# A change to a kernel

A Trainium2 kernel in raw Bass. Each change is traced through the code before it is run; then its result is given, and at the end why.

## The inputs

From the reference program:

~~~python
D_MODEL = 1024
BATCH = 1
SEQ = 256
DEPTH = 2
GRID_W = 64
CTX_LEN = 256
D_FF = ((8 * D_MODEL // 3 + 255) // 256) * 256
HALF_STEP = 0.5
N_MOD = 9
RMS_EPS = 1e-6
NEG_INF = -1e30
CONV_CH = D_MODEL // 4
CONV_K = 3
POOL_CH = D_MODEL // 4
POOL_WINDOWS = (2, 4, 8, 16)
POOL_GROUP = POOL_CH // 4
NA_HEAD_DIM = 64
NA_CH = D_MODEL // 2
NA_HEADS = NA_CH // NA_HEAD_DIM
NA_KH_MAX = 8
NA_KW = 16
NA_QC = 16
NA_KB = NA_QC + NA_KW - 1
D_MIX = CONV_CH + POOL_CH + NA_CH
OFF_B = CONV_CH
OFF_C = 2 * CONV_CH
OFF_P = 3 * CONV_CH
OFF_Q = 3 * CONV_CH + POOL_CH
OFF_K = OFF_Q + NA_CH
OFF_V = OFF_K + NA_CH
D_IN = OFF_V + NA_CH
HEAD_DIM = 64
SWA_Q_HEADS = 8
SWA_KV_HEADS = 2
SWA_WINDOW = 128
SB_HEADS = 8
SB_Q_BLOCK = 128
MOBA_HEADS = 8
MOBA_BLOCK = 256
MOBA_TOPK = 3
MOBA_Q_CHUNK = 16
BRANCH_WIDTH = 512
N_BRANCHES = 3
D_FF_2 = 2816
CONV_WIDTH = 3
ROPE_THETA = 10000.0
D_IN_2 = sum(IN_SIZES)
_drawn_inputs = setup_inputs
def setup_inputs(seed=0):
    out = dict(first_inputs(seed))
    for name, value in second_inputs(seed + 1).items():
        if name != "x":
            out[name + "_2"] = value
    return out
def setup_inputs(seed=0):
    import zlib
    import numpy as np
    out = dict(_drawn_inputs(seed))
    spreads = {}
    factors = {'b_mod': 2.696,
     'norm_g': 3.592,
     'rpb': 8.0,
     'norm_mix_2': 3.762,
     'sinks_2': 7.261,
     'norm_ffn_2': 2.798,
     'conv_b_2': 5.707,
     'norm_final_2': 2.822}
    for name, (base, spread) in spreads.items():
        noise = np.random.default_rng([zlib.crc32(name.encode()), seed]).standard_normal(out[name].shape)
        drawn = base * np.exp(spread * noise) if base else spread * noise
        out[name] = __import__('jax').numpy.asarray(drawn.astype(out[name].dtype))
    for name, factor in factors.items():
        out[name] = (out[name] * factor).astype(out[name].dtype)
    return out
~~~

## The kernel

This version passes the check below. Parts that the changes do not touch are left out, as marked.

~~~python
import concourse.bass as bass
from concourse import mybir
from contextlib import ExitStack
import numpy as np
F32 = mybir.dt.float32
F32R = mybir.dt.float32r
ALU = mybir.AluOpType
ACT = mybir.ActivationFunctionType
AX = mybir.AxisListType
P = 128
D = 1024
KD = D // P
S = 256
# ... lines 14 to 19 left out
HD = 64
SCALE = HD ** -0.5
N_IN = 20
# ... lines 23 to 29 left out
SLOTS = 4
# ... lines 31 to 33 left out
START_QUADS = 4
FIRST_QUADS = (2, 3, 0, 1)
LAYER_QUADS = 9 * D // QUAD
def constant_table():
# ... lines 38 to 68 left out
    at, cols = 0, {}
    for name, a in parts.items():
        cols[name] = (at, at + a.shape[1])
# ... lines 72 to 77 left out
        self.kind, self.n, self.k, self.width, self.source, self.start = kind, n, k, width, source, start
        self.more = more
        self.quads = more.get("quads", False)
        self.stride = 4
def build_program(nc, x, c, ctx, c_ctx, w_mod, b_mod, norm_g, ffn_w_in, ffn_w_out, w_in, conv_w, pool_w,
                  pool_scale, rpb, w_out, final_g, norm_mix_2, w_in_2, b_gate_2, sinks_2, w_branch_2,
                  w_out_2, norm_ffn_2, w_up_2, conv_w_2, conv_b_2, w_down_2, norm_final_2, consts, out):
    K = 1024
# ... lines 86 to 100 left out
    H_hi = fixed("H_hi", [P, KD, 512], F32R, region["h"])
    H_lo = fixed("H_lo", [P, KD, 512], F32R, region["h"] + 16 * K)
    G_hi = fixed("G_hi", [P, 8, 512], F32R, region["g"])
    G_lo = fixed("G_lo", [P, 8, 512], F32R, region["g"] + 16 * K)
    U = fixed("U", [P, N_IN, 512], F32, region["g"])
# ... lines 106 to 120 left out
    H2_hi = fixed("H2_hi", [P, KD, S], F32R, region["x"] + 32 * K)
    H2_lo = fixed("H2_lo", [P, KD, S], F32R, region["x"] + 40 * K)
    U2 = fixed("U2", [P, N_QKV, S], F32, region["g"])
    merged = fixed("merged", [P, KD, S], F32, region["g"] + 30 * K)
    T2 = fixed("T2", [P, KD, S], F32, region["g"] + 30 * K)
    T_half = [fixed("T_half0", [P, KD, S], F32, region["g"] + 32 * K), fixed("T_half1", [P, KD, S], F32, region["g"] + 8 * K)]
    XG_hi = fixed("XG_hi", [P, KD, S], F32R, region["mod"])
    XG_lo = fixed("XG_lo", [P, KD, S], F32R, region["mod"] + 8 * K)
# ... lines 129 to 134 left out
    raw = fixed("raw", [P, SLOTS, 1024], F32, region["raw"])
# ... lines 136 to 204 left out
    bank = [psum[:, b, :] for b in range(8)]
# ... lines 206 to 222 left out
    lo_done = sem("lo_done")
    acc_done = sem("acc_done")
    acc_free = sem("acc_free")
# ... lines 226 to 245 left out
    rstd_spread = sem("rstd_spread")
    xg_hi = sem("xg_hi")
    xg_lo = sem("xg_lo")
    gain_done = sem("gain_done")
    stat_mixed = sem("stat_mixed")
    rs_done = sem("rs_done")
    rs_copied = sem("rs_copied")
# ... lines 253 to 256 left out
    h_hi_done = sem("h_hi_done")
    h_lo_done = sem("h_lo_done")
# ... lines 259 to 297 left out
    merge_step = sem("merge_step")
# ... lines 299 to 305 left out
    quads = [START_QUADS]
# ... lines 307 to 309 left out
        ph = Phase(kind, n, k, width, source, units[0], **more)
        ph.g0 = hidden[0]
        ph.gm0 = hidden[0] - GLU_TILES
        ph.h0 = splits[0] - KD
# ... lines 314 to 317 left out
        if kind in ("glu", "conv_glu"):
# ... lines 319 to 347 left out
        nm = dict(kind=kind, r=n_norm[0], h0=splits[0], a0=affines[0], f0=shifts[0], x0=raws[0], rs0=rs_count[0],
                  sq0=sets["sq"], add0=sets["add"], set0=sets["set"], root0=sets["root"], half0=sets["half"], **more)
# ... lines 350 to 396 left out
    def ffn(width, w1, w2, seg, stats, conv_layer=None, quads_at=(), then_read={}):
        for third, tiles in enumerate(THIRDS):
            gemm("glu" if conv_layer is None else "conv_glu", 2 * tiles, KD, width,
                 pair_source(w1, third), pair=True, layer=conv_layer, third=third, quads=("glu", third) in quads_at)
            for read in then_read.get(third, ()):
                plan.append(("mod_read", read))
            gemm("residual", KD, tiles, width, plain_source(w2, 0, third * 8, tiles), seg=seg,
                 stats=stats and third == 2, moving="g", norm_next=n_norm[0], hidden_end=hidden[0],
                 quads=("residual", third) in quads_at)
# ... lines 406 to 425 left out
        width = S if last else 512
# ... lines 427 to 452 left out
        ffn(S, w_up_2[layer], w_down_2[layer], None, True, conv_layer=layer)
# ... lines 454 to 503 left out
        for pair in range(4):
# ... lines 505 to 543 left out
        for pair in range(4):
# ... lines 545 to 560 left out
    for kind, ph in plan:
# ... lines 562 to 612 left out
    for kind, ph in plan:
# ... lines 614 to 634 left out
        ph = at_["fill"]
# ... lines 636 to 684 left out
        if ph.kind in ("glu",) or (m == "h" and ph.more.get("dst") == "U"):
# ... lines 686 to 692 left out
    def _(sp):
# ... lines 694 to 705 left out
        def load(ph, i, u):
# ... lines 707 to 709 left out
            kk, cc = weights.shape[1], weights.shape[2]
            at_least(sp, lo_done, t - 3)
            sp.dma_start(raw[:, slot, 0:kk * cc].rearrange("p (k c) -> p k c", c=cc), weights).then_inc(raw_in[slot], 16)
# ... lines 713 to 716 left out
        for kind, ph in plan:
# ... lines 718 to 744 left out
    def _(act):
        def split_ahead(ph, u, i):
            t = ph.start + u + AHEAD + ph.stride * i
            slot = (ph.start + u + AHEAD) % SLOTS
            if isinstance(t, int) and t >= total:
                return
            act.wait_ge(raw_in[slot], 16 * ((ph.start + u + AHEAD) // SLOTS + 1) + 16 // SLOTS * ph.stride * i)
            at_least(act, acc_done, t - 3)
            act.activation(w_hi[:, slot, :], raw[:, slot, :], ACT.Copy).then_inc(hi_done, 1)
# ... lines 754 to 768 left out
        def first_split(t):
            act.wait_ge(raw_in[t], 16)
            act.activation(w_hi[:, t, :], raw[:, t, :], ACT.Copy).then_inc(hi_done, 1)
# ... lines 772 to 794 left out
        def high_half(nm, s, k):
            seg = nm["seg"]
            act.wait_ge(n_mul, nm["a0"] + KD * s + k + 1)
            act.activation(H_hi[:, k, s * S:s * S + S], nm["tile"][:, k, :], ACT.Identity,
                           bias=modv[:, seg, 0, k, s:s + 1]).then_inc(h_hi_done, 1)
        def residual_halves(ph):
# ... lines 801 to 807 left out
            split_ahead(ph, 1, 1)
            square_half(nm, 1, 4)
            split_ahead(ph, 2, 1)
            square_half(nm, 1, 5)
            high_half(nm, 0, 0)
            high_half(nm, 0, 1)
            split_ahead(ph, 3, 1)
            square_half(nm, 1, 6)
# ... lines 816 to 823 stand in the diff
            squares = k == "residual" and ph.more["stats"]
            def square_after(f):
                act.wait_ge(acc_free, ph.start + f + 1)
                src = X[:, f, 0:ph.width] if ph.more["seg"] is not None else X2[:, f, :]
                nm = ph.more.get("raw_split")
                square(ph.more["norm_next"], f, src, vec("final_g", f) if nm and nm["kind"] == "double" else None)
                if nm:
                    if nm["kind"] == "double":
                        act.wait_ge(gain_done, 1)
                    act.activation(XG_hi[:, f, :], src, ACT.Copy, scale=gain_of(nm, f)).then_inc(xg_hi, 1)
            width = ph.width
            if squares:
                act.activation(warm[:, ph.more["norm_next"]:ph.more["norm_next"] + 1], eps[:, 0:1], ACT.Sqrt)
# ... lines 837 to 843 stand in the diff
                    v = u
                    b = (ph.start + v) % 4
                    if k == "glu":
                        step_end = ph.start + ph.stride * (i + 1)
                        if v < 2:
                            act.wait_ge(acc_done, t + 1)
                            at_least(act, acc_free, step_end - ph.stride - 2 + 2 * v)
                            act.activation(sil[:, v, 0:width], bank[b][:, 0:width], ACT.Silu).then_inc(silu_done, 1)
                        else:
                            act.wait_ge(acc_free, step_end + 2 * (v - 3))
                            act.activation(G_hi[:, 2 * i + v - 2, 0:width], g32[:, v - 2, 0:width],
                                           ACT.Copy).then_inc(g_hi_done, 1)
                    elif k == "conv_glu":
# ... lines 857 to 865 left out
                        if first and "raw_first" in ph.more:
                            act.wait_ge(rs_done, ph.more["raw_first"]["rs0"] + u + 1)
                        else:
                            act.wait_ge(acc_done, t + 1)
                        if u < 2:
                            at_least(act, g_mul_done, g - GLU_TILES - 1)
                            dst = sil
                        else:
                            at_least(act, g_lo_done, g - 1)
                            dst = g32
# ... lines 876 to 891 stand in the diff
            else:
                repeat(act, n4, step)
            if left:
# ... lines 895 to 897 left out
            if k == "conv_glu":
                for e in range(2):
                    hidden_hi(ph, n4 - 1, e)
        def hidden_hi(ph, i, e):
            act.wait_ge(g_mul_done, ph.gm0 + 2 * i + e + 1)
            act.activation(G2_hi[:, 2 * i + e, :], g32[:, e, 0:S], ACT.Copy).then_inc(g_hi_done, 1)
# ... lines 904 to 906 left out
        def act_norm_stats(nm):
# ... lines 908 to 916 left out
            if "next" in nm:
                split_ahead(nm["next"], 0, 0)
# ... lines 919 to 924 left out
            ins.then_inc(rms_done, 1)
        def act_norm(nm):
            r, width = nm["r"], nm.get("width", S)
# ... lines 928 to 933 stand in the diff
                first_split(1)
                act.wait_ge(mod_ready, 1)
                for k in range(KD):
                    act.wait_ge(n_mul, nm["a0"] + k + 1)
                    for s in range(2):
                        ins = act.activation(H_hi[:, k, s * S:s * S + S], T1[:, k, s * S:s * S + S], ACT.Identity,
                                             bias=modv[:, 0, 0, k, s:s + 1])
                    ins.then_inc(h_hi_done, 1)
# ... lines 942 to 951 left out
            elif nm["kind"] in ("plain", "double"):
                for k in range(KD):
                    act.wait_ge(n_mul, nm["a0"] + k + 1)
                    act.activation(H2_hi[:, k, :], T2[:, k, :], ACT.Copy).then_inc(h_hi_done, 1)
# ... lines 956 to 968 left out
        def act_unit(at_, q, part, parts):
# ... lines 970 to 972 left out
            if part == parts - 1:
# ... lines 974 to 976 left out
                act.wait_ge(acc_done, ph.start + q + 1)
                if at_["block"] == 1:
                    act.activation(U[:, f, 0:width], src, ACT.Copy).then_inc(acc_free, 1)
                elif f < N_QKV:
                    act.activation(U2[:, f, :], src, ACT.Copy).then_inc(acc_free, 1)
# ... lines 982 to 984 left out
        def act_scores(j):
# ... lines 986 to 990 left out
            if what == "near":
                cols = [(0, 512, 0)]
            elif what == "ctx":
                cols = [(0, S, 0), (S, 512, 1)]
            else:
                cols = [(0, P, 0), (P, 384, 1)]
# ... lines 997 to 1005 left out
        def act_turn(j):
# ... lines 1007 to 1010 left out
            act.activation(probs_t[:, n % 2, :, 0:w], turn2[:, :, 0:w], ACT.Copy).then_inc(pt_copy, 1)
# ... lines 1012 to 1049 left out
        for kind, ph in plan:
# ... lines 1051 to 1061 left out
    def _(dve):
        def split_ahead(ph, u, i):
            t = ph.start + u + AHEAD + ph.stride * i
            slot = (ph.start + u + AHEAD) % SLOTS
            if isinstance(t, int) and t >= total:
                return
            dve.wait_ge(hi_done, t + 1)
            dve.tensor_tensor(w_lo[:, slot, :], raw[:, slot, :], w_hi[:, slot, :].bitcast(F32),
                              ALU.subtract).then_inc(lo_done, 1)
# ... lines 1071 to 1083 left out
        def dve_gains():
            dve.wait_ge(init_copy, n_row_tiles)
            dve.tensor_tensor(gain2[:, :], vec("final_g", 0, KD), vec("norm_mix", 0, KD), ALU.mult).then_inc(gain_done, 1)
# ... lines 1087 to 1090 left out
        def quad_sums(q, to=None):
            flat = modv[:, :, :, :, :].rearrange("p g a k s -> p (g a k s)")
            dst = flat[:, bass.ds(8 * (q if to is None else to), 8)].rearrange("p (u s) -> p u s", s=2)
            src = bank[7][:, :].rearrange("p (u j r) -> p u r j", j=4, r=32)[:, :, 0:2, :]
            dve.wait_ge(quad_turned, q + 1)
            dve.tensor_reduce(dst, src, AX.X, ALU.add).then_inc(quad_summed, 1)
        def first_split(t):
            dve.wait_ge(hi_done, t + 1)
            dve.tensor_tensor(w_lo[:, t, :], raw[:, t, :], w_hi[:, t, :].bitcast(F32), ALU.subtract).then_inc(lo_done, 1)
# ... lines 1100 to 1113 left out
        def first_norm(nm):
# ... lines 1115 to 1120 left out
            for k in range(KD):
# ... lines 1122 to 1124 left out
                for s in range(2):
                    cols = slice(s * S, s * S + S)
# ... lines 1127 to 1138 left out
            for k in range(KD):
                dve.wait_ge(h_hi_done, k + 1)
                for s in range(2):
                    cols = slice(s * S, s * S + S)
                    ins = dve.scalar_tensor_tensor(H_lo[:, k, cols], T1[:, k, cols], modv[:, 0, 0, k, s:s + 1],
                                                   H_hi[:, k, cols].bitcast(F32), ALU.add, ALU.subtract)
                ins.then_inc(h_lo_done, 1)
                if k == 2:
                    first_split(2)
        def dve_mod(seg, part):
# ... lines 1149 to 1151 left out
            dst = modv[:, seg, a0:a1, :, :].rearrange("p a k s -> p (a k) s")
# ... lines 1153 to 1168 left out
        def spread_raw(ph, u):
            nm = ph.more["raw_first"]
            o = bank[(ph.start + u) % 4][:, 0:S]
            dve.wait_ge(acc_done, ph.start + u + 1)
            dve.tensor_tensor(o, o, spread_copy[:, :], ALU.mult).then_inc(rs_done, 1)
        def raw_low(ph, f):
            nm = ph.more["raw_split"]
            src = X[:, f, 0:S] if nm["kind"] == "double" else X2[:, f, :]
            dve.wait_ge(xg_hi, nm["x0"] + f + 1)
            if nm["kind"] == "double":
                dve.wait_ge(gain_done, 1)
            dve.scalar_tensor_tensor(XG_lo[:, f, :], src, gain_of(nm, f), XG_hi[:, f, :].bitcast(F32), ALU.mult, ALU.subtract) \
               .then_inc(xg_lo, 1)
        def evict_half(ph, nm, s, u):
            f = 4 + u
            o, cols = bank[(ph.start + u) % 4], slice(s * S, s * S + S)
            if s == 0:
                dve.wait_ge(half_done, nm["half0"] + u + 1)
            else:
                dve.wait_ge(acc_done, ph.start + f + 1)
            dve.scalar_tensor_tensor(X[:, f, cols], o[:, cols], modv[:, ph.more["seg"], 2, f, s:s + 1], X[:, f, cols],
                                     ALU.mult, ALU.add).then_inc(half_free if s == 0 else acc_free, 1)
        def diag_half(nm, s):
            cols = slice(2 * s, 2 * s + 2)
            dve.wait_ge(rms_done, nm["set0"] + s + 1)
            dve.reciprocal(rstd_tok[:, cols], rstd_tok[:, cols]).then_inc(rstd_done, 1)
# ... lines 1195 to 1198 left out
        def scale_half(nm, s, k):
# ... lines 1200 to 1203 left out
            if s == 1:
                dve.wait_ge(h_lo_done, nm["h0"] + k + 1)
            dve.scalar_tensor_tensor(nm["tile"][:, k, :], X[:, k, s * S:s * S + S], modv[:, seg, 1, k, s:s + 1], STATS[s][:, 0:S],
                                     ALU.mult, ALU.mult).then_inc(n_mul, 1)
        def low_half(nm, s, k):
            cols = slice(s * S, s * S + S)
            dve.wait_ge(h_hi_done, nm["h0"] + KD * s + k + 1)
            dve.scalar_tensor_tensor(H_lo[:, k, cols], nm["tile"][:, k, :], modv[:, nm["seg"], 0, k, s:s + 1],
                                     H_hi[:, k, cols].bitcast(F32), ALU.add, ALU.subtract).then_inc(h_lo_done, 1)
        def residual_halves(ph):
            nm = ph.more["halves"]
            split_ahead(ph, 0, 1)
# ... lines 1216 to 1219 left out
            split_ahead(ph, 1, 1)
            evict_half(ph, nm, 1, 1)
            scale_half(nm, 0, 0)
            scale_half(nm, 0, 1)
            split_ahead(ph, 2, 1)
            evict_half(ph, nm, 1, 2)
# ... lines 1226 to 1241 stand in the diff
            if nm_first:
                dve.wait_ge(rs_copied, nm_first["x0"] // KD + 1)
            if k == "residual":
                dve.wait_ge(acc_free, ph.start)
                if m_of(ph) == "merged":
                    dve.wait_ge(final_mul, KD)
                if ph.more["seg"] is not None:
                    dve.wait_ge(mod_ready, 2 * ph.more["seg"] + 2)
# ... lines 1250 to 1260 stand in the diff
                    if k == "glu":
                        if v >= 2:
                            g = ph.g0 + 2 * i + v - 2
                            dve.wait_ge(acc_done, t + 1)
                            dve.wait_ge(silu_done, g + 1)
                            at_least(dve, g_lo_done, g - 1)
                            dve.tensor_tensor(g32[:, v - 2, 0:width], bank[b][:, 0:width], sil[:, v - 2, 0:width],
                                              ALU.mult).then_inc(acc_free, 2)
                    elif k == "conv_glu":
                        layer, third = ph.more["layer"], ph.more["third"]
                        f = (0 if u < 2 else FT) + third * 8 + 2 * i + u % 2
                        dst = (sil if u < 2 else g32)[:, u % 2, 0:S]
# ... lines 1273 to 1276 left out
                        dve.scalar_tensor_tensor(dst[:, 1:S], bank[b][:, 0:S - 1],
                                                 vec("conv_w_2", (layer * 3 + 1) * 2 * FT + f), dst[:, 1:S],
                                                 ALU.mult, ALU.add).then_inc(conv1_done, 1)
                        dve.wait_ge(conv1_done, m + 1)
                        dve.scalar_tensor_tensor(dst[:, 2:S], bank[b][:, 0:S - 2],
                                                 vec("conv_w_2", layer * 3 * 2 * FT + f), dst[:, 2:S],
                                                 ALU.mult, ALU.add).then_inc(acc_free, 1)
                        if u >= 2:
                            dve.wait_ge(acc_free, t + 1)
                            dve.wait_ge(silu_done, ph.g0 + 2 * i + u - 1)
                            dve.tensor_tensor(g32[:, u - 2, 0:S], g32[:, u - 2, 0:S], sil[:, u - 2, 0:S], ALU.mult) \
                               .then_inc(g_mul_done, 1)
                    elif k == "residual":
                        f = 4 * i + u
                        dve.wait_ge(acc_done, t + 1)
                        if ph.more["seg"] is None:
                            dve.tensor_tensor(X2[:, f, :], bank[b][:, 0:S], X2[:, f, :], ALU.add).then_inc(acc_free, 1)
                        else:
                            for s in range(width // S):
                                cols = slice(s * S, s * S + S)
                                ins = dve.scalar_tensor_tensor(X[:, f, cols], bank[b][:, cols],
                                                               modv[:, ph.more["seg"], 2, f, s:s + 1], X[:, f, cols],
                                                               ALU.mult, ALU.add)
# ... lines 1300 to 1313 stand in the diff
                        g = gates[:, 8 * i + 2 * u:8 * i + 2 * u + 2, :].rearrange("p f t -> p (f t)")
                        m = merged[:, 2 * u:2 * u + 2, :].rearrange("p f t -> p (f t)")
                        tmp = sil[:, u % 2, :]
                        dve.wait_ge(gate_done, 3 * ph.more["layer"] + i + 1)
                        dve.wait_ge(acc_done, t + 1)
                        if i == 0:
                            dve.tensor_tensor(m, bank[b][:, :], g, ALU.mult).then_inc(acc_free, 1)
                        else:
                            dve.tensor_tensor(tmp, bank[b][:, :], g, ALU.mult).then_inc(acc_free, 1)
                            dve.wait_ge(acc_free, t + 1)
                            dve.tensor_tensor(m, m, tmp, ALU.add).then_inc(merge_step, 1)
                            dve.wait_ge(merge_step, ph.merge0 + 4 * (i - 1) + u + 1)
                    if ph.quads and u == 1:
# ... lines 1327 to 1342 left out
        def dve_norm_stats(nm):
# ... lines 1344 to 1349 left out
            if nm["kind"] == "double":
                dve.wait_ge(stat_done, nm["set0"] + 1)
                dve.tensor_scalar(rstd_tok[:, 2:4], STAT[:, 0:2], EPS, None, ALU.mult).then_inc(rstd_done, 1)
# ... lines 1353 to 1357 left out
            for tb in range(width // P):
                ins = dve.tensor_scalar(rstd_diag[:, tb, :], ident, rstd_tok[:, tb:tb + 1], None, ALU.mult)
            ins.then_inc(diag_done, 1)
        def dve_norm(nm):
            width, kind = nm.get("width", S), nm["kind"]
            if nm.get("halves"):
                for k in range(KD + 2):
                    if k < KD:
# ... lines 1366 to 1371 stand in the diff
                return
            dve.wait_ge(rstd_spread, nm["set0"] + 1)
            if kind == "mod":
                dve.wait_ge(mod_ready, 2 * nm["seg"] + 1)
                m0 = nm["f0"]
                for k in range(KD + 2):
                    if k < KD:
                        dve.tensor_tensor(T1[:, k, 0:width], X[:, k, 0:width], STAT[:, 0:width], ALU.mult) \
                           .then_inc(n_mul, 1)
                    if k >= 2:
                        dve.wait_ge(n_aff, m0 + k - 1)
                        dve.tensor_copy(H_hi[:, k - 2, 0:width], T1[:, k - 2, 0:width]).then_inc(h_hi_done, 1)
            elif kind == "final":
                name, at0 = nm["gain"]
                for k in range(KD):
                    dve.scalar_tensor_tensor(T2[:, k, :], X2[:, k, :], vec(name, at0 + k), STAT[:, 0:S],
                                             ALU.mult, ALU.mult).then_inc(final_mul, 1)
# ... lines 1389 to 1394 stand in the diff
            for k in range(KD):
                dve.scalar_tensor_tensor(X2[:, k, :], X[:, k, 0:S], vec("final_g", k), STAT[:, 0:S],
                                         ALU.mult, ALU.mult).then_inc(final_mul, 1)
        def dve_conv_in(mx):
            layer, streams = mx["layer"], mx["streams"]
            w, d0 = streams * S, mx["dve0"]
            dve.wait_ge(acc_free, mx["unit_of"][5])
            dve.tensor_tensor(U[:, 0:2, 0:w], U[:, 4:6, 0:w], U[:, 0:2, 0:w], ALU.mult).then_inc(mix_dve, 1)
            for j in range(2):
                z = U[:, j, 0:w].rearrange("p (s t) -> p s t", t=S)
                y = U[:, 4 + j, 0:w].rearrange("p (s t) -> p s t", t=S)
                dve.wait_ge(mix_act, mx["act0"] + j + 1)
                dve.scalar_tensor_tensor(y[:, :, 1:S], z[:, :, 0:S - 1], vec("conv_w", layer * 6 + j), y[:, :, 1:S],
                                         ALU.mult, ALU.add).then_inc(mix_dve, 1)
                dve.wait_ge(mix_dve, d0 + 2 * j + 2)
                dve.scalar_tensor_tensor(y[:, :, 0:S - 1], z[:, :, 1:S], vec("conv_w", layer * 6 + 4 + j), y[:, :, 0:S - 1],
                                         ALU.mult, ALU.add).then_inc(mix_dve, 1)
        def dve_conv_out(mx):
# ... lines 1413 to 1416 left out
            dve.tensor_tensor(y, y, U[:, 2:4, 0:w], ALU.mult).then_inc(mix_dve, 1)
# ... lines 1418 to 1421 left out
        def dve_pooled(mx):
            w = mx["streams"] * S
            dve.wait_ge(mix_act, mx["act0"] + 2 + 2 * mx["streams"])
# ... lines 1425 to 1450 left out
        def dve_swap(at_):
# ... lines 1452 to 1454 left out
            if at_["layer"] == 0:
                dve.wait_ge(s_small, 16 + 64 * DEPTH)
                dve.tensor_scalar(sink[:, :], sink[:, :], -1.0, None, ALU.mult).then_inc(sink_neg, 1)
# ... lines 1458 to 1492 left out
        def dve_weights(j):
# ... lines 1494 to 1502 left out
            if what == "near":
                cols = [(0, 512, 0)]
            elif what == "ctx":
                cols = [(0, S, 0), (S, 512, 1)]
            else:
                cols = [(0, P, 0), (P, 384, 1)]
# ... lines 1509 to 1528 left out
            dve.scalar_tensor_tensor(sb_z[:, z["pair"], :, :], score2[:, :, 0:384], SCALE, mask, ALU.mult, ALU.add) \
# ... lines 1530 to 1577 left out
        for kind, ph in plan:
# ... lines 1579 to 1598 left out
    def _(pool):
# ... lines 1600 to 1625 left out
        def square_sum_halves(nm):
# ... lines 1627 to 1633 left out
            for s in range(2):
                cols = slice(s * S, s * S + S)
# ... lines 1636 to 1639 left out
        def pool_gemm(ph):
# ... lines 1641 to 1656 left out
            elif k == "branch":
                for u in range(4):
                    for e in range(2):
                        f = 2 * u + e
                        pool.wait_ge(h_hi_done, ph.h0 + 2 * u + 2)
                        pool.tensor_tensor(H2_lo[:, f, :], merged[:, f, :], H2_hi[:, f, :].bitcast(F32),
                                           ALU.subtract).then_inc(h_lo_done, 1)
        def pool_mixers(mx):
            streams = mx["streams"]
# ... lines 1666 to 1672 left out
            for s in range(streams):
# ... lines 1674 to 1678 left out
                src, dst = pool_a, pool_b
                for g, (left, right, lo_, hi_) in enumerate(((1, 0, 1, 280), (1, 1, 2, 279), (2, 2, 4, 277), (4, 4, 8, 272))):
# ... lines 1681 to 1685 left out
                    src, dst = dst, src
                step(pool.tensor_tensor(pool_c[:, s, :, :], pool_c[:, s, :, :], U[:, 6:8, a:a + S], ALU.subtract))
                assert n[0] == mx["q_pool"][s]
        def pool_rope(r):
# ... lines 1690 to 1692 left out
            pool.tensor_tensor(U2[:, t0:t0 + w, :], U2[:, t0:t0 + w, :], cos, ALU.mult).then_inc(rope_pool, 1)
        def pool_norm(nm):
# ... lines 1695 to 1699 left out
            elif kind != "final" and not nm.get("halves"):
                src, hi, lo = (T1, H_hi, H_lo) if kind == "mod" else (T2, H2_hi, H2_lo)
                for k in range(KD):
                    pool.wait_ge(h_hi_done, nm["h0"] + k + 1)
                    pool.tensor_tensor(lo[:, k, 0:width], src[:, k, 0:width], hi[:, k, 0:width].bitcast(F32),
                                       ALU.subtract).then_inc(h_lo_done, 1)
        for kind, ph in plan:
# ... lines 1707 to 1724 left out
    def _(pe):
# ... lines 1726 to 1753 left out
        def pe_ring_quad(q):
            for half in range(2):
                pe.wait_ge(quad_in[half], 16 * (q - 2))
                pe_quad(q, half, quad_ring[half])
# ... lines 1758 to 1778 left out
        def product(o, slot, k, xh, xl, start, stop):
            wh, wl = (w[:, slot, k * P:k * P + P] for w in (w_hi, w_lo))
            pe.matmul(o, wh, xh, start=start, stop=False)
            pe.matmul(o, wl, xh, start=False, stop=False)
            return pe.matmul(o, wh, xl, start=False, stop=stop)
        def residual_halves(ph):
            nm, kk = ph.more["halves"], ph.k
            for s in range(2):
                cols = slice(s * S, s * S + S)
                for u in range(4):
                    t, b = ph.start + 4 + u, (ph.start + u) % 4
                    if s == 0:
                        pe.wait_ge(lo_done, t + 1)
                        pe.wait_ge(acc_free, t - 3)
                    else:
                        pe.wait_ge(half_free, nm["half0"] + u + 1)
                        if u == 1:
                            stats_half(nm, 0)
                        if u == 2:
                            spread_half(nm, 0)
                    for k in range(kk):
                        if ph.more["moving"] == "y":
                            xh, xl = U_r[:, Y_HI[k], cols], U_r[:, Y_LO[k], cols]
                        else:
                            xh, xl = G_hi[:, k, cols], G_lo[:, k, cols]
                        ins = product(bank[b][:, cols], b, k, xh, xl, k == 0, k == kk - 1)
                    ins.then_inc(half_done if s == 0 else acc_done, 1)
# ... lines 1806 to 1832 stand in the diff
            for tb in range(2):
                pe.matmul(STATS[s][:, tb:tb + 1], sq_sum[:, s * S + tb * P:s * S + tb * P + P], ones[:, 0:1], start=tb == 0, stop=False)
            pe.wait_ge(sq_done, nm["sq0"] + 8 + 4 * s)
            for tb in range(2):
                ins = pe.matmul(STATS[s][:, tb:tb + 1], sq[:, 1, s * S + tb * P:s * S + tb * P + P], ones[:, 0:1],
                                start=False, stop=tb == 1)
            ins.then_inc(stat_done, 1)
        def spread_half(nm, s):
            pe.wait_ge(diag_done, nm["set0"] + s + 1)
            pe.matmul(STATS[s][:, 0:S], ones[:, :], rstd_diag[:, 2 * s:2 * s + 2, :], start=True, stop=True) \
# ... lines 1843 to 1848 stand in the diff
            if ph.kind == "branch":
                pe.wait_ge(o_done, ph.more["outs"])
            def step(i, first, last, n_units=ph.stride):
                raw = ph.more.get("raw_first") if first else None
                if ph.kind == "branch":
                    xh, xl = O_hi, O_lo
                elif raw:
                    xh, xl = XG_hi, XG_lo
                elif m != "y":
                    xh, xl = moving_of(ph)
                for u in range(n_units):
                    t = ph.start + u + ph.stride * i
                    b = (ph.start + u) % 4
                    v = u
                    b_w = b
                    if ph.quads and u == 1:
                        pe_ring_quad(ph.quad0 + i)
# ... lines 1866 to 1871 stand in the diff
                            pe.wait_ge(acc_free, ph.start - 2)
                            if ph.more["seg"] is not None:
                                pe.wait_ge(silu_done, ph.more["hidden_end"])
                            order = [(v, k) for v in range(joint) for k in range(kk - 2)] + \
                                    [(v, k) for k in range(kk - 2, kk) for v in range(joint)]
                        else:
# ... lines 1878 to 1890 stand in the diff
                            pe.matmul(o, wh, xh[:, k, 0:width], start=k == 0, stop=False)
                            pe.matmul(o, wl, xh[:, k, 0:width], start=False, stop=False)
                            ins = pe.matmul(o, wh, xl[:, k, 0:width], start=False, stop=k == kk - 1)
                            if k == kk - 1:
                                ins.then_inc(acc_done, 1)
                        continue
                    if u < joint:
                        continue
# ... lines 1899 to 1905 stand in the diff
                    at_least(pe, acc_free, value)
                    if ph.kind == "branch":
                        for half in range(2):
                            for k in range(kk):
# ... lines 1910 to 1914 left out
                                ins = pe.matmul(o, wh, xl[:, 4 * i + k, :], start=False, stop=k == kk - 1)
                    elif m == "y":
                        for k in range(kk):
                            ins = y_product(ph, bank[b], b_w, k, k == 0, k == kk - 1)
# ... lines 1919 to 1927 left out
                    ins.then_inc(acc_done, 1)
# ... lines 1929 to 1953 left out
        def pe_stats(nm):
            width = stat_width(nm)
            if spread_read:
                pe.wait_ge(*spread_read[-1])
            pe.wait_ge(sq_added, nm["add0"] + KD - 2)
            for tb in range(width // P):
                pe.matmul(STAT[:, tb:tb + 1], sq_sum[:, tb * P:tb * P + P], ones[:, 0:1], start=tb == 0, stop=False)
            pe.wait_ge(sq_done, nm["sq0"] + KD)
            for tb in range(width // P):
                ins = pe.matmul(STAT[:, tb:tb + 1], sq[:, 1, tb * P:tb * P + P], ones[:, 0:1], start=False,
                                stop=tb == width // P - 1)
            ins.then_inc(stat_done, 1)
        def pe_spread(nm):
            width = stat_width(nm)
            pe.wait_ge(diag_done, nm["set0"] + 1)
            pe.matmul(STAT[:, 0:width], ones[:, :], rstd_diag[:, 0:width // P, :], start=True, stop=True) \
              .then_inc(rstd_spread, 1)
            if nm["kind"] in ("mod", "first"):
                spread_read.append((n_mul, nm["a0"] + KD))
            elif nm["kind"] != "final":
                spread_read.append((acc_free, nm["next"].start + 4))
# ... lines 1975 to 1997 left out
        def pe_mix_step(at_, k):
# ... lines 1999 to 2006 left out
            if first:
                pe.wait_ge(lo_done, ph.start + Y_JOINT)
                pe.wait_ge(acc_free, ph.start)
            for v in range(Y_JOINT):
                b = (ph.start + v) % 4
                ins = y_product(ph, bank[b], b, k, first, last)
                if last:
                    ins.then_inc(acc_done, 1)
        def pe_unit(at_, q, part, parts):
# ... lines 2016 to 2019 left out
            if part == 0:
                pe.wait_ge(lo_done, t + 1)
# ... lines 2022 to 2028 left out
            if part == parts - 1:
                ins.then_inc(acc_done, 1)
# ... lines 2031 to 2056 left out
        def pe_scores(at_, j):
# ... lines 2058 to 2072 left out
            for q0, a, b, k0 in segs:
                for e in range(2):
                    rows_ = slice(HD * e, HD * e + HD)
                    if at_["block"] == 1:
                        q, kk = U[rows_, 8 + pair, q0:q0 + P], U[rows_, 12 + pair, k0:k0 + b - a]
                    elif what == "swa":
                        q = U2[rows_, pair, q0:q0 + P]
                        kk = (U2[rows_, 4, 0:b - a] if pair // 2 == e else k_swap[rows_, 0:b - a])
                    else:
                        q, kk = U2[rows_, 18 + pair, q0:q0 + P], U2[rows_, 22 + pair, 0:b - a]
                    ins = pe.matmul(score2[:, e, a:b], q, kk, start=True, stop=True)
            ins.then_inc(sc_done, 1)
        def pe_turn(at_, j):
# ... lines 2086 to 2090 left out
            if what == "near":
                cols = [0, P, 2 * P, 3 * P]
            elif what == "ctx":
                cols = [0, S, P, S + P]
            else:
                cols = [0, P, 2 * P]
# ... lines 2097 to 2188 left out
        for kind, ph in plan:
# ... lines 2190 to 2220 left out
~~~

## The check

Each version is built for the chip and then run in the instruction-level simulator with its race detector on. The run must end, and the outputs must be finite and agree with the reference within bounds. A version can fail by a data race, a semaphore race, a deadlock, NaN or inf, wrong values, a read of memory that it has not written, or a refusal by the build. The simulator fills memory that was never written with NaN and refuses most reads of bytes that still belong to an earlier tile.

## Change 1, to the kernel above

~~~diff
--- before.py
+++ after.py
@@ -816,8 +816,10 @@
             high_half(nm, 0, 2)
             high_half(nm, 0, 3)
             square_half(nm, 1, 7)
+            high_half(nm, 0, 4)
+            high_half(nm, 0, 5)
             split_ahead(nm["next"], 0, 0)
-            for k in range(4, KD):
+            for k in range(6, KD):
                 high_half(nm, 0, k)
         def act_gemm(ph):
             k = ph.kind
@@ -837,7 +839,9 @@
             def step(i, first, last, n_units=ph.stride):
                 for u in range(n_units):
                     t = ph.start + u + ph.stride * i
-                    if not (first and u == 0 and ("raw_first" in ph.more or "halved" in ph.more)):
+                    ahead = 0 if not first else 3 if "halved" in ph.more and width == S else \
+                        1 if "raw_first" in ph.more or "halved" in ph.more else 0
+                    if u >= ahead:
                         split_ahead(ph, u, i)
                     if squares and not (first and u == 0):
                         square_after(4 * i + u - 1)
@@ -876,16 +880,18 @@
                         act.activation(dst[:, u % 2, 0:S], bank[b][:, 0:S], ACT.Identity,
                                        scale=vec("conv_w_2", (layer * 3 + 2) * 2 * FT + f),
                                        bias=vec("conv_b_2", layer * 2 * FT + f)).then_inc(conv0_done, 1)
-                    elif k == "branch" and i == 2:
-                        for e in range(2):
-                            f = 2 * u + e
-                            act.wait_ge(merge_step, ph.merge0 + 4 + u + 1)
-                            ins = act.activation(H2_hi[:, f, :], merged[:, f, :], ACT.Copy)
-                        ins.then_inc(h_hi_done, 2)
+                    elif k == "branch" and i == 2 and u > 0:
+                        merged_hi(u - 1)
+            def merged_hi(u):
+                act.wait_ge(merge_step, ph.merge0 + 4 + u + 1)
+                for e in range(2):
+                    ins = act.activation(H2_hi[:, 2 * u + e, :], merged[:, 2 * u + e, :], ACT.Copy)
+                ins.then_inc(h_hi_done, 2)
             n4, left = phase_steps(ph)
             if k == "branch":
                 for i in range(n4):
                     step(i, i == 0, i == n4 - 1)
+                merged_hi(3)
             elif "halves" in ph.more:
                 step(0, True, False)
                 residual_halves(ph)
@@ -928,6 +934,8 @@
             if nm.get("halves"):
                 for k in range(KD):
                     high_half(nm, 1, k)
+                    if k in (1, 4) and nm["next"].width == S:
+                        split_ahead(nm["next"], 1 if k == 1 else 2, 0)
                 return
             if nm["kind"] == "first":
                 first_split(0)
@@ -1226,16 +1234,21 @@
             for k in range(2):
                 scale_half(nm, 0, k + 2)
                 low_half(nm, 0, k)
-            split_ahead(ph, 3, 1)
             evict_half(ph, nm, 1, 3)
             for k in range(2, 4):
                 scale_half(nm, 0, k + 2)
                 low_half(nm, 0, k)
-            split_ahead(nm["next"], 0, 0)
+            split_ahead(ph, 3, 1)
             for k in range(4, KD):
                 if k + 2 < KD:
                     scale_half(nm, 0, k + 2)
                 low_half(nm, 0, k)
+            split_ahead(nm["next"], 0, 0)
+        def scaled_store(ph, u):
+            t = ph.start + u
+            dve.wait_ge(acc_done, t + 1)
+            dve.tensor_scalar(U[:, ph.more["f0"] + u, 0:ph.width], bank[t % 4][:, 0:ph.width], SCALE, None, ALU.mult) \
+               .then_inc(acc_free, 1)
         def dve_gemm(ph):
             k, width = ph.kind, ph.width
             nm_first = ph.more.get("raw_first")
@@ -1250,11 +1263,11 @@
             def step(i, first, last, n_units=ph.stride):
                 raw = first and nm_first is not None
                 if raw and k == "conv_glu":
-                    for u in range(3):
-                        spread_raw(ph, u)
+                    spread_raw(ph, 2)
                 for u in range(n_units):
                     t = ph.start + u + ph.stride * i
-                    if not (first and u == 0 and (raw or "halved" in ph.more)):
+                    narrow = first and "halved" in ph.more and width == S
+                    if u >= (3 if narrow else 1 if first and (raw or "halved" in ph.more) else 0):
                         split_ahead(ph, u, i)
                     v = u
                     b = (ph.start + v) % 4
@@ -1300,14 +1313,15 @@
                             ins.then_inc(acc_free, 1)
                         if "raw_split" in ph.more and not (first and u == 0):
                             raw_low(ph, f - 1)
+                    elif k == "store" and first and ph.more.get("scale_first"):
+                        if not (narrow and u < 2):
+                            scaled_store(ph, u)
                     elif k == "store":
                         f = ph.more["f0"] + 4 * i + u
                         dst = U if ph.more["dst"] == "U" else U2
                         dve.wait_ge(acc_done, t + 1)
                         if raw:
                             dve.tensor_tensor(dst[:, f, 0:width], bank[b][:, 0:width], spread_copy[:, :], ALU.mult).then_inc(acc_free, 1)
-                        elif first and ph.more.get("scale_first"):
-                            dve.tensor_scalar(dst[:, f, 0:width], bank[b][:, 0:width], SCALE, None, ALU.mult).then_inc(acc_free, 1)
                         else:
                             dve.tensor_copy(dst[:, f, 0:width], bank[b][:, 0:width]).then_inc(acc_free, 1)
                     elif k == "branch":
@@ -1366,6 +1380,10 @@
                         scale_half(nm, 1, k)
                     if k >= 2:
                         low_half(nm, 1, k - 2)
+                    if k in (2, 5) and nm["next"].width == S:
+                        u = 0 if k == 2 else 1
+                        scaled_store(nm["next"], u)
+                        split_ahead(nm["next"], u + 1, 0)
                 return
             if kind == "first":
                 first_norm(nm)
@@ -1389,6 +1407,10 @@
             else:
                 dve.tensor_copy(spread_copy[:, :], spread_of(nm)).then_inc(rs_copied, 1)
                 for k in range(KD):
+                    if k == 4 and nm["next"].kind == "conv_glu":
+                        dve.wait_ge(rs_copied, nm["x0"] // KD + 1)
+                        spread_raw(nm["next"], 0)
+                        spread_raw(nm["next"], 1)
                     src = X[:, k, 0:S] if kind == "double" else X2[:, k, :]
                     dve.scalar_tensor_tensor(T2[:, k, :], src, gain_of(nm, k), spread_of(nm), ALU.mult, ALU.mult).then_inc(n_mul, 1)
         def dve_renorm():
@@ -1806,27 +1828,54 @@
         def step_halved(ph):
             nm = ph.more["halved"]
             streams = ph.width // S
+            def half_unit(s, u, k):
+                cols = slice(s * S, s * S + S)
+                b = (ph.start + u) % 4
+                return product(bank[b][:, cols], b, k, H_hi[:, k, cols], H_lo[:, k, cols], k == 0, k == KD - 1)
+            def weights_of(u):
+                pe.wait_ge(lo_done, ph.start + u + 1)
+                pe.wait_ge(acc_free, ph.start + u - 3)
             for s in range(streams):
-                cols = slice(s * S, s * S + S)
-                for u in range(4):
-                    t, b = ph.start + u, (ph.start + u) % 4
-                    if s == 0:
-                        pe.wait_ge(lo_done, t + 1)
-                        pe.wait_ge(acc_free, t - 3)
-                        if u == 1:
-                            stats_half(nm, 1)
-                        if u == 2:
+                final = s == streams - 1
+                first = nm["h0"] + KD * s + 1
+                if s == 0:
+                    weights_of(0)
+                    weights_of(1)
+                    for k in range(4):
+                        pe.wait_ge(h_lo_done, first + k)
+                        half_unit(0, 0, k)
+                        half_unit(0, 1, k)
+                    weights_of(2)
+                    for k in range(4):
+                        half_unit(0, 2, k)
+                    stats_half(nm, 1)
+                    for k in range(4, KD):
+                        pe.wait_ge(h_lo_done, first + k)
+                        for u in range(3):
+                            ins = half_unit(0, u, k)
+                            if final and k == KD - 1:
+                                ins.then_inc(acc_done, 1)
+                        if k == 6:
                             spread_half(nm, 1)
-                    else:
-                        if ph.quads and u == 1:
-                            pe_ring_quad(ph.quad0)
+                    weights_of(3)
+                    for k in range(KD):
+                        ins = half_unit(0, 3, k)
+                    if final:
+                        ins.then_inc(acc_done, 1)
+                else:
+                    for k in range(KD):
+                        pe.wait_ge(h_lo_done, first + k)
+                        for u in range(2):
+                            ins = half_unit(s, u, k)
+                            if k == KD - 1:
+                                ins.then_inc(acc_done, 1)
+                    if ph.quads:
+                        pe_ring_quad(ph.quad0)
+                    for u in range(2, 4):
                         if ph.quads and u == 3:
                             pe_quad_turn(ph.quad0)
-                    for k in range(KD):
-                        if u == 0:
-                            pe.wait_ge(h_lo_done, nm["h0"] + KD * s + k + 1)
-                        ins = product(bank[b][:, cols], b, k, H_hi[:, k, cols], H_lo[:, k, cols], k == 0, k == KD - 1)
-                    if s == streams - 1:
+                        for k in range(KD):
+                            ins = half_unit(s, u, k)
                         ins.then_inc(acc_done, 1)
         def stats_half(nm, s):
             pe.wait_ge(sq_added, nm["add0"] + 6 + 3 * s)
@@ -1843,6 +1892,27 @@
               .then_inc(rstd_spread, 1)
             if s == 1:
                 spread_read.append((n_mul, nm["a0"] + 2 * KD))
+        def raw_units(ph, n, nm):
+            kk = ph.k
+            def raw_product(v, k):
+                b = (ph.start + v) % 4
+                return product(bank[b][:, 0:S], b, k, XG_hi[:, k, :], XG_lo[:, k, :], k == 0, k == kk - 1)
+            for v in range(n):
+                pe.wait_ge(lo_done, ph.start + v + 1)
+                pe.wait_ge(acc_free, ph.start + v - 3)
+                if v == n - 1:
+                    pe_stats(nm)
+                for k in range(kk - 2):
+                    if v == 0:
+                        pe.wait_ge(xg_lo, nm["x0"] + k + 1)
+                    raw_product(v, k)
+            pe_spread(nm)
+            for k in range(kk - 2, kk):
+                pe.wait_ge(xg_lo, nm["x0"] + k + 1)
+                for v in range(n):
+                    ins = raw_product(v, k)
+                    if k == kk - 1:
+                        ins.then_inc(acc_done, 1)
         def pe_gemm(ph):
             width, kk = ph.width, ph.k
             m = ph.more.get("moving", "h")
@@ -1866,6 +1936,9 @@
                     if ph.quads and u == 3:
                         pe_quad_turn(ph.quad0 + i)
                     joint = ph.joint if first else 0
+                    if joint and u == 0 and raw:
+                        raw_units(ph, joint, raw)
+                        continue
                     if joint and u == 0:
                         pe.wait_ge(lo_done, t + joint)
                         if m == "g":
@@ -1878,13 +1951,7 @@
                             at_least(pe, acc_free, ph.start - (1 if m == "merged" else 0))
                             order = [(v, k) for k in range(kk) for v in range(joint)]
                         for v, k in order:
-                            if raw and v == 0:
-                                if k == 2:
-                                    pe_stats(raw)
-                                if k == 5:
-                                    pe_spread(raw)
-                                pe.wait_ge(xg_lo, raw["x0"] + k + 1)
-                            elif v == 0:
+                            if v == 0:
                                 pe.wait_ge(*moving_wait(ph, k))
                             wh, wl = (w[:, (b + v) % 4, k * P:k * P + P] for w in (w_hi, w_lo))
                             o = bank[(b + v) % 4][:, 0:width]
@@ -1899,7 +1966,7 @@
                     if first and m == "y" and u < Y_JOINT:
                         continue
                     pe.wait_ge(lo_done, t + 1)
-                    if first or ph.more.get("pair"):
+                    if first or ph.kind == "glu":
                         value = ph.start + ph.stride * i - (2 if v == 0 and not (first and ph.kind == "branch") else 0)
                     else:
                         value = t - 3
~~~

### Trace

1. The hunks, in order.
   - ACT `residual_halves`: `high_half(0,4)` and `(0,5)` go before `split_ahead(nm["next"],0,0)`.
   - ACT `step`: `ahead` skips 3 splits for a narrow halved phase, otherwise 1 or 0.
   - ACT branch: `merged_hi` runs one unit later, with a trailing `merged_hi(3)`.
   - ACT `act_norm`: splits 1 and 2 of a narrow next phase are issued inside the high-half loop.
   - DVE `residual_halves`: `split_ahead(ph,3,1)` and `split_ahead(next,0,0)` move later; `scaled_store` is new (PSUM bank to `U`, `acc_free`).
   - DVE `step`: of the loop's three `spread_raw` calls only `spread_raw(ph,2)` stays; split skips are matched; scaled stores change place.
   - DVE `dve_norm`: scaled stores 0 and 1 with splits 1 and 2; `spread_raw` 0 and 1 at `k == 4`.
   - PE: `step_halved` is reordered, `raw_units` replaces the raw joint order, and `pair` becomes `kind == "glu"` in the `acc_free` wait.

2. The split distance comes first, because many waits depend on it. AHEAD is not printed. The wait `acc_done, t - 3` and the residual using `split_ahead(ph,0..3,1)` fit AHEAD = 3. Let N be the next phase's start, with two residual steps before it, so ph.start = N-8. `split_ahead(ph,3,1)` is then t = N-8+3+3+4 = N+2, and `split_ahead(next,0,0)` is N+3. PE `weights_of(0)` and `weights_of(1)` need `lo_done` N+1 and N+2, given by `split_ahead(ph,1,1)` and `(ph,2,1)`, which DVE issues before the moved lines.

3. Can the moved DVE splits deadlock against `step_halved`? PE takes units 0 and 1 for k = 0..3, waiting on `h_lo_done` up to first+3. DVE has issued `low_half(0,0..3)` before `split_ahead(ph,3,1)`. PE then needs N+3 for unit 2, which that split gives. `stats_half(nm,1)` needs the squares; ACT's `square_half(1,7)` follows `evict_half(1,3)`, which DVE issues earlier still. PE's k = 4..6 need lows 4..6, all before DVE's `split_ahead(next,0,0)`. That split waits for ACT's N+3 split, placed after highs 4 and 5, whose scales DVE issues before low 3 is finished. No cycle.

4. Do the interleaved groups spoil accumulation? Units 0, 1 and 2 lie in three banks, each with one open group, `k == 0` starting it. Stream 1 starts in a bank only after stream 0 has finished there. The Trainium skill's PSUM page says the first matmul clears bits of the whole bank on its quadrants and leaves the data, so finished columns survive. PE's `acc_free` waits N-3 to N cover each bank's last eviction.

5. Does the earlier `stats_half(nm,1)` collide with DVE reading the first half's spread? Formerly PE had waited for all eight `h_lo_done` of stream 0; now it has waited for four. `scale_half(0,6)` and `(0,7)` may still read `STATS[0]` while PE writes `STATS[1]`. The same bank would be a collision under the PSUM page's bank and quadrant rule. The definition of `STATS` is left out. Both entries are indexed from column 0 up to S, as two separate views, while `STAT` takes widths up to 512 by itself. The printed lines suggest two banks but do not prove it.

6. Narrow halved phase, with one stream: PE increments `acc_done` for units 0, 1 and 2 at k = 7, without needing any stream-1 norm result beyond the diagonal for `spread_half(1)`. DVE enters scaling of stream 1 after that spread. At k = 2 it runs `scaled_store` 0, waiting for N+1, then `split_ahead` 1, waiting `hi_done` N+5. ACT issues that split after `high_half(1,1)`, whose multiply DVE issued at k = 1. At k = 5 the pair is store 1 and split 2; ACT splits after high 4, whose multiply came at k = 4. No loop.
   Later, ACT skips u = 0..2 and splits u = 3; DVE does the same with `u >= 3`, and stores only u = 2 and 3. Counts: with the early stores and splits, `acc_free` gains 4 and the splits are 4.

7. Is `U` free when the early stores write it? `pe_scores` reads queries at `U[.., 8 + pair]`, so f0 = 8 fits; tile f sits at 2f KiB, giving 16 to 20 KiB. `T_half0` is at 32 to 40 KiB and `T_half1` at 8 to 16 KiB, so neither is touched. `G_lo` at 16 to 32 KiB is read by the residual; PE's `acc_done` for N comes after those matmuls, and PE matmuls complete in order. Pool's writes there precede PE's reads. The dropped `dst` selection assumes `scale_first` goes to `U`; only block 1 reads `U` queries, and the plan line setting it is left out. DVE may read PSUM and write SBUF, so `tensor_scalar` is legal.

8. `raw_units` with joint 3: v = 0 waits `lo_done` N+1, `acc_free` N-3; v = 2 waits N+3 and N-1. Bank (N+2)%4 held unit N-2, and N-1 evictions include it. Splits for N..N+2 were issued in the residual's second step. `xg_lo` is awaited by v = 0 for k = 0..5; later v follow in PE order. `pe_stats` precedes the last unit's products, `pe_spread` comes after its k = 5. Then k = 6 and 7 wait `xg_lo` x0+7 and x0+8. No later DVE work is needed for these two `xg_lo` waits themselves. Increments come in order 0, 1, 2.

9. DVE at `k == 4` of the norm waits `rs_copied` for its own copy, then `acc_done` N+1 and N+2. Step 8 shows PE reaches them without any n_mul. The remaining `spread_raw(ph,2)` keeps the first three `rs_done` increments in order; ACT waits `rs0 + u + 1`. The in-place writes hit banks of finished groups. `STAT` is still protected by `acc_free` N+4, which DVE gives only after the norm.

10. For `conv_glu` at i = 1, u = 0, the wait becomes t-3 = N+1 rather than N+2. One `acc_free` per unit is given by the last DVE read of the bank, after `conv1_done`, itself after ACT's first tap. Unit N is thus wholly read before bank N%4 is written again. `glu`, whose DVE adds 2 at once, retains the old rule.

11. Branch, i = 2: u = 1..3 copy 0..2, then `merged_hi(3)` copies the last. Waits are merge0+5 to merge0+8, matching DVE's second set of four. Each gives +2 on `h_hi_done`; Pool wants 2u+2. Splits issued ahead of the copies help PE rather than block it, and nothing in branch waits for the copies except later consumers.

12. The riskiest new access is `stats_half(nm,1)` beside the first half's scale reads; separate `STATS` views close it if they are separate banks, which is not printed. The early `U` stores close on `acc_done` N+1, and the other counts balance. The forecast is a pass.

Verdict before the run: it passes the check (chance of passing: 77 in 100).

### Result

The version passed the check. It also gave the right result on a Trainium2 chip.

## Why change 1 passed

A near version failed with a data race:

~~~text
RaceCondition: Single-core race (core 0)
READ(spread_copy_81) without proper synchronization with prior op WRITE(spread_copy_81) which is DVE instruction #1419, but this READ is only synchronized with DVE instructions through #1418.
Prior Instruction I-9432 : DVE TensorCopy wait:S[rstd_spread]>=12 out=[dt.float32@spread_copy_81_set:[[256, 128], [1, 256]]] in=[dt.float32@psum_set+2048:[[4096, 128], [1, 256]]]  update:S[rs_copied]++1
[cut]
~~~

From that version to this one:

~~~diff
--- before.py
+++ after.py
@@ -1409,4 +1409,5 @@
                 for k in range(KD):
                     if k == 4 and nm["next"].kind == "conv_glu":
+                        dve.wait_ge(rs_copied, nm["x0"] // KD + 1)
                         spread_raw(nm["next"], 0)
                         spread_raw(nm["next"], 1)
~~~

The easiest place to break is the new block at `k == 4` in `dve_norm`. There `spread_raw` 0 and 1 read `spread_copy[:, :]`, which DVE itself writes a few instructions earlier with `dve.tensor_copy(spread_copy[:, :], spread_of(nm)).then_inc(rs_copied, 1)`. Formerly all `spread_raw` calls stood in `step`, behind `dve_gemm`'s `dve.wait_ge(rs_copied, nm_first["x0"] // KD + 1)`. Moving two of them ahead of that wait takes them out of its cover.

The line that keeps them right is `dve.wait_ge(rs_copied, nm["x0"] // KD + 1)` directly above them. Without it the near version failed: the message names a read of `spread_copy_81` synchronized with DVE only through instruction 1418, while the write is 1419, the TensorCopy that increments `rs_copied`. The reader is likely the first `spread_raw(nm["next"], 0)`; the message cuts its name off. Its `acc_done` wait orders it after PE, not after that copy.

The rule comes from the message and agrees with the Trainium skill's VectorE page, which says program order and the DRAIN do not make a read-after-write on that engine safe. The same page lists one intervening DVE op among the things that removed the stale read it measured, and four multiplies stand in between here. The near version's fault is therefore shown by the race detector only; no chip run of it is given.

The trace in hindsight. Step 9 decided it: "waits `rs_copied` for its own copy" names the protecting line, though without saying what a missing wait would cost. Step 2's placing is right: N+1 and N+2 "given by `split_ahead(ph,1,1)` and `(ph,2,1)`". With its start N-8 and AHEAD 3, these calls give t = N and N+1, which are exactly units 0 and 1 in `lo_done` N+1 and N+2 counts. Step 3's "needs N+3 for unit 2, which that split gives" is right as a count: t = N+2 gives `lo_done` N+3. Steps 2 and 3 rest on the unprinted AHEAD, step 5 on `STATS`, step 7 on the plan line. The pass settles steps 5 and 7 for the simulator.

To carry over. When a DVE read is moved ahead of the phase that used to open with a semaphore wait, check that the wait on the DVE write of the same buffer moves with it; program order on that engine does not replace it.
